# A change to a kernel

A Trainium2 kernel in raw Bass. Each change is traced through the code before it is run; then its result is given, and at the end why.

## The inputs

From the reference program:

~~~python
D_MODEL = 2048
BATCH = 1
SEQ = 512
DEPTH = 1
GRID_W = 64
CTX_LEN = 256
DIFF_HEADS = 8
DIFF_HALF = 64
DIFF_VDIM = 2 * DIFF_HALF
DIFF_W = DIFF_HEADS * DIFF_VDIM
MLSTM_HEADS = 8
MLSTM_DHEAD = 128
ML_W = MLSTM_HEADS * MLSTM_DHEAD
MLSTM_CONV = 5
MLSTM_CHUNK = 64
N_GATES = 4
MIX_W = DIFF_W + ML_W
IN_SPLITS = (DIFF_W, 2 * DIFF_W, 3 * DIFF_W, 3 * DIFF_W + 2 * ML_W,
             3 * DIFF_W + 3 * ML_W, 3 * DIFF_W + 4 * ML_W)
IN_COLS = 3 * DIFF_W + 4 * ML_W + N_GATES * MLSTM_HEADS
Q_BLOCK = 128
ROPE_BASE = 10000.0
PEER_HEADS = 8
PEER_NKEYS = 128
PEER_EXPERTS = PEER_NKEYS * PEER_NKEYS
PEER_DQ = 256
PEER_TOPK = 16
PEER_TOKEN_BLOCK = 128
DEEPNORM_ALPHA = (2.0 * DEPTH) ** 0.25
DEEPNORM_BETA = (8.0 * DEPTH) ** -0.25
LN_EPS = 1e-5
RMS_EPS = 1e-6
kernel_name = 'hybrid_diffattn_mlstm_peer_dit'
_drawn_inputs = setup_inputs
def setup_inputs(seed: int = 0) -> dict:
    key = jax.random.key(seed)
    ks = jax.random.split(key, 26)
    f32 = jnp.float32
    D, L, H = D_MODEL, DEPTH, MLSTM_HEADS
    def nrm(k, shape, s):
        return s * jax.random.normal(k, shape, f32)
    fgate_bias = jnp.linspace(3.0, 6.0, H, dtype=f32)
    gate_b = jnp.stack([nrm(ks[10], (L, H), 0.1),
                        fgate_bias + nrm(ks[11], (L, H), 0.1),
                        nrm(ks[12], (L, H), 0.1),
                        fgate_bias + nrm(ks[13], (L, H), 0.1)], axis=1)
    return {
        'x': nrm(ks[0], (BATCH, SEQ, D), 1.0),
        'c': nrm(ks[1], (BATCH, D), 1.0),
        'ctx': nrm(ks[2], (BATCH, CTX_LEN, D), 1.0),
        'c_ctx': nrm(ks[3], (D,), 1.0),
        'w_ada': nrm(ks[4], (L, D, 6 * D), 0.5 * D ** -0.5),
        'b_ada': nrm(ks[5], (L, 6 * D), 0.02),
        'w_in': nrm(ks[6], (L, D, IN_COLS), D ** -0.5),
        'conv_w': nrm(ks[7], (L, MLSTM_CONV, 2 * ML_W), MLSTM_CONV ** -0.5),
        'conv_b': nrm(ks[8], (L, 2 * ML_W), 0.02),
        'gate_b': gate_b,
        'diff_lambda': nrm(ks[9], (L, 4, DIFF_HALF), 0.1),
        'diff_norm_g': 1.0 + nrm(ks[14], (L, DIFF_VDIM), 0.02),
        'mlstm_norm_g': 1.0 + nrm(ks[15], (L, MLSTM_DHEAD), 0.02),
        'w_out': nrm(ks[16], (L, MIX_W, D), DEEPNORM_BETA * MIX_W ** -0.5),
        'ln1_g': 1.0 + nrm(ks[17], (L, D), 0.02),
        'ln1_b': nrm(ks[18], (L, D), 0.02),
        'ln2_g': 1.0 + nrm(ks[19], (L, D), 0.02),
        'ln2_b': nrm(ks[20], (L, D), 0.02),
        'peer_wq': nrm(ks[21], (L, D, PEER_HEADS * PEER_DQ), D ** -0.5),
        'peer_keys': nrm(ks[22], (L, 2, PEER_HEADS, PEER_NKEYS, PEER_DQ // 2), (PEER_DQ // 2) ** -0.5),
        'peer_u': nrm(ks[23], (L, PEER_EXPERTS, D), D ** -0.5),
        'peer_v': nrm(ks[24], (L, PEER_EXPERTS, D), DEEPNORM_BETA * (PEER_HEADS * PEER_TOPK) ** -0.5),
    }
def setup_inputs(seed=0):
    import zlib
    import numpy as np
    out = dict(_drawn_inputs(seed))
    spreads = {}
    factors = {'ctx': 3.04,
     'b_ada': 5.445,
     'conv_w': 3.541,
     'conv_b': 8.0,
     'diff_lambda': 8.0,
     'diff_norm_g': 8.0,
     'mlstm_norm_g': 8.0,
     'ln1_g': 2.82,
     'ln1_b': 2.84,
     'ln2_g': 2.919,
     'ln2_b': 2.871,
     'peer_wq': 7.441,
     'peer_keys': 7.458,
     'peer_u': 8.0,
     'peer_v': 7.443}
    for name, (base, spread) in spreads.items():
        noise = np.random.default_rng([zlib.crc32(name.encode()), seed]).standard_normal(out[name].shape)
        drawn = base * np.exp(spread * noise) if base else spread * noise
        out[name] = jnp.asarray(drawn.astype(out[name].dtype))
    for name, factor in factors.items():
        out[name] = (out[name] * factor).astype(out[name].dtype)
    return out
~~~

## The kernel

This version passes the check below. Parts that the changes do not touch are left out, as marked.

~~~python
import numpy as np
from contextlib import ExitStack
import concourse.bass as bass
from concourse import mybir
P = 128
D = 2048
KT = D // P
SEQ, CTX = 512, 256
T = SEQ + CTX
LT, CT = SEQ // P, CTX // P
H = 8
HD = 128
HALF = 64
NGATES = 4
CONV = 5
PAD = CONV // 2
GRID_W = 64
TOPK = 16
# ... lines 19 to 24 left out
CHUNK = 512
# ... lines 26 to 32 stand in the diff
WBUF = 4
QUARTERS = H * NPROJ * 4
NEG = -3.0e38
DT = 3
# ... lines 37 to 41 left out
GC = 16
# ... lines 43 to 49 stand in the diff
    with ExitStack() as top:
        def sb(name, shape, dt=f32, ctx=top):
            return ctx.enter_context(nc.sbuf_tensor(name, shape, dt))
        at = {}
        def sb_at(name, shape, dt=f32, ctx=top):
            at[name] = -(-nc.sbuf_base // 32) * 32
            return sb(name, shape, dt, ctx)
        def over(name, under, shape, dt=f32, skip=0):
            return nc.alloc_sbuf_tensor_at(name, shape, dt, offset=at[under] + skip)
# ... lines 59 to 73 stand in the diff
        colv = sb("colv", [P, 20, H], ctx=phase_a)
        m0b = sb("m0b", [P, 2, H], ctx=phase_a)
        Mrow = sb("Mrow", [H, 2, SEQ], ctx=phase_a)
        s_small = sem("small_loaded")
# ... lines 78 to 100 left out
        R = over("R", "hH", [P, SH_CHUNKS * CHUNK], skip=2 * KT * CHUNK * 4 + KT * P * 4)
        s_hh = sem("inputs_high")
        with b1:
# ... lines 104 to 114 left out
            with nc.Block() as block:
# ... lines 116 to 122 stand in the diff
                    sp.dma_start(lam4[:].rearrange("p a d -> p (a d)"), lamv.partition_broadcast(P)).then_inc(s_small, 16)
                    sp.dma_start(wg[:], wgate.rearrange("(k p) g -> p k g", p=P)).then_inc(s_small, 16)
                    wv = wada.rearrange("(k p) n -> p k n", p=P)
                    sp.dma_start(wr[:, 0, :, :], wv[:, :, 0:CHUNK]).then_inc(s_wa[0], 16)
                    sp.dma_start(wr[:, 1, :, :], wv[:, :, CHUNK:2 * CHUNK]).then_inc(s_wa[1], 16)
                    sp.dma_start(hT[:, :, 0:SEQ], xT.rearrange("(k p) t -> p k t", p=P)).then_inc(s_x, 16)
                    sp.dma_start(hT[:, :, SEQ:T], cxT.rearrange("(k p) t -> p k t", p=P)).then_inc(s_x, 16)
                    wv4 = wada.rearrange("(k p) (n c) -> p k n c", p=P, c=CHUNK)
                    with sp.Fori(1, SH_CHUNKS // 2) as n:
                        for j in range(2):
                            sp.wait_ge(s_ada_pe, 2 * n + j - 1)
                            sp.dma_start(wr[:, j, :, :], wv4[:, :, 2 * n + j, :]).then_inc(s_wa[j], 16)
# ... lines 135 to 138 left out
                def _(act):
# ... lines 140 to 210 left out
        s_tab = sem("tables_loaded")
        pe_qtr, act_evac, pool_w = sem("proj_quarters_summed"), sem("proj_kept"), sem("proj_weights_split")
        ml_stored, at_stored = sem("ml_out_stored"), sem("at_out_stored")
        dve_conv, act_silu = sem("conv_done"), sem("conv_silu_done")
# ... lines 215 to 222 left out
        act_exp, dve_w, pe_t = sem("scores_exp"), sem("weights"), sem("weights_turned")
# ... lines 224 to 238 stand in the diff
            rawc = sb("rawc", [P, CTX + 2 * PAD], ctx=phase_a)
# ... lines 240 to 243 left out
            vaug = sb("vaug", [P, LT + CT, HD + 2], ctx=phase_a)
            kw = sb("kw", [P, 2, CT, HD], ctx=phase_a)
            onesH = sb("onesH", [H, P], ctx=phase_a)
            C0 = sb("C0", [P, 2, HD + 1], ctx=phase_a)
# ... lines 248 to 254 stand in the diff
            gE = over("gE", "G", [H, 2, T], skip=24 * T)
            ones8 = over("ones8", "G", [H, T], skip=32 * T)
# ... lines 257 to 276 left out
            nm = sb("nm", [P, 2], ctx=phase_a)
# ... lines 278 to 283 stand in the diff
            TILE = {k: i for i, k in enumerate(MLK + DFK)}
# ... lines 285 to 290 stand in the diff
                    for g, dst in enumerate((gI[:, 0, :], gF[:, 0, :], gI[:, 1, :], gF[:, 1, :])):
                        sp.dma_start(dst, gts_dram[g * H:(g + 1) * H, :]).then_inc(s_gate_mv, 16)
                    sp.dma_start(rp[:].rearrange("p a t -> p (a t)"), rope).then_inc(s_tab, 16)
                    sp.dma_start(cw[:].rearrange("p a t -> p (a t)"), convw).then_inc(s_tab, 16)
                    sp.dma_start(cb[:], convb).then_inc(s_tab, 16)
                    for b in range(WBUF):
                        sp.dma_start(WR[:, b, :, :], wseq[b]).then_inc(w_loaded[b], 16)
                    def weights(r):
# ... lines 299 to 310 stand in the diff
                    def half(h, kind, j):
                        tile = TILE[kind]
# ... lines 313 to 317 left out
                        for q in (2 * j, 2 * j + 1):
                            pe.wait_ge(pool_w, 4 * NPROJ * h + 4 * tile + q + 1)
# ... lines 320 to 351 left out
                    def st(h, t):
# ... lines 353 to 357 left out
                    def nsum(h, t):
# ... lines 359 to 365 left out
                        bank = 5 if t % 2 == 0 else 3
# ... lines 367 to 373 stand in the diff
                        pe.wait_ge(dve_hn, h + 1)
# ... lines 375 to 396 left out
                    def turn(h, q):
                        pe.wait_ge(dve_w, 4 * h + q + 1)
                        if q == 0:
                            pe.wait_ge(act_v, h + 1)
                        else:
                            pe.wait_ge(dve_pn, 4 * h + q)
# ... lines 403 to 410 stand in the diff
                    def outT(h):
                        pe.wait_ge(dve_an, h + 1)
                        for t in range(LT):
                            last = pe.transpose(PS[:, 6, t * P:(t + 1) * P], on[:, t, :], ident)
                        last.then_inc(pe_o, 1)
                    def stage_a(h):
                        half(h, "dq", 0); m1(h); half(h, "dq", 1); m2(h)
                        half(h, "dk", 0); st(h, 0); st(h, 1); half(h, "dk", 1); st(h, 2); st(h, 3)
                        half(h, "dv", 0); nsum(h, 0); nsum(h, 1); half(h, "dv", 1); nsum(h, 2); nsum(h, 3)
                        m5(h)
                    def stage_b(h, proj):
                        g = h + 1
                        if proj: half(g, "mq", 0)
                        rot(h)
                        if proj: half(g, "mq", 1)
                        scores(h, 0)
                        if proj: half(g, "mk", 0)
                        turn(h, 0); scores(h, 1)
                        if proj: half(g, "mk", 1)
                        pv(h, 0)
                        if proj: half(g, "mv", 0)
                        turn(h, 1); scores(h, 2)
                        if proj: half(g, "mv", 1)
                        pv(h, 1)
# ... lines 435 to 441 stand in the diff
                        half(0, kind, 1)
# ... lines 443 to 458 left out
                def _(act):
# ... lines 460 to 525 left out
                    def exps(h, q):
                        act.wait_ge(dve_max, 4 * h + q + 1)
                        for a in range(2):
                            act.activation(E[:, a, 0:SEQ], PS[:, 3 + a, :], ACT.Exp, scale=HALF ** -0.5, bias=nm[:, a:a + 1],
                                           accum_out=Z[:, 0, a:a + 1])
                            last = act.activation(E[:, a, SEQ:T], PS[:, 5, a * CTX:(a + 1) * CTX], ACT.Exp, scale=HALF ** -0.5,
                                                  bias=nm[:, a:a + 1], accum_out=Z[:, 1, a:a + 1])
# ... lines 533 to 539 left out
                    def stage_b(h, proj):
# ... lines 541 to 550 left out
                        if proj: keep_mv(g)
                        keep_wt(h, 2)
                        exps(h, 3)
# ... lines 554 to 559 stand in the diff
                    act.drain()
                    act.activation(gE[:], gE[:], ACT.Ln, bias=1.0).then_inc(s_lf1, 1)
# ... lines 562 to 573 left out
                def _(pool):
# ... lines 575 to 609 left out
                def _(dve):
# ... lines 611 to 623 left out
                    def ctx_keys(h):
                        dve.tensor_scalar(Mh[:].rearrange("p d t -> p (d t)"), Mrow[:].rearrange("p d t -> p (d t)"),
                                          ident[0:H, bass.ds(h, 1)], None, ALU.mult)
                        dve.wait_ge(pe_m1, h + 1)
                        dve.tensor_copy(vaug[:, LT:LT + CT, 0:HD], PS[:, 7, 0:CTX].rearrange("p (t c) -> p t c", c=HD))
                        for d in range(2):
                            for t in range(CT):
                                last = dve.tensor_scalar(kw[:, d, t, :], PS[:, 7, (2 + t) * P:(3 + t) * P],
                                                         colv[:, 16 + d * CT + t, bass.ds(h, 1)], HD ** -0.5, ALU.mult, ALU.mult)
                        last.then_inc(dve_m1, 1)
                    def decayed_queries(h):
                        dve.wait_ge(act_g, h + 1)
                        for d in range(2):
                            last = dve.tensor_tensor(G[:, d, :], G[:, d, :], mq[:], ALU.mult)
                        last.then_inc(dve_qg, 1)
                    def decayed_scores(h, t):
                        dve.wait_ge(pool_d, 4 * h + t + 1)
# ... lines 641 to 647 stand in the diff
                        dve.scalar_tensor_tensor(sqd[:], src, 1.0, src, ALU.mult, ALU.mult, accum_out=o)
# ... lines 649 to 651 left out
                    def divide(h, t):
# ... lines 653 to 689 left out
                    def maxima(h, q):
                        dve.wait_ge(pe_s, 4 * h + q + 1)
                        dve.tensor_reduce(mx[:, 0:2], PS[:, 3:5, :], AX.X, ALU.max)
                        dve.tensor_reduce(mx[:, 2:4], PS[:, 5, :].rearrange("p (a c) -> p a c", a=2), AX.X, ALU.max)
                        dve.drain()
                        dve.tensor_tensor(nm[:], mx[:, 0:2], mx[:, 2:4], ALU.max)
                        dve.drain()
                        dve.tensor_scalar(nm[:], nm[:], -HALF ** -0.5, None, ALU.mult).then_inc(dve_max, 1)
                    def weights(h, q):
                        dve.wait_ge(act_exp, 4 * h + q + 1)
                        dve.tensor_tensor(rz[:], Z[:, 0, :], Z[:, 1, :], ALU.add)
                        dve.drain()
                        dve.reciprocal(rz[:], rz[:])
                        dve.drain()
                        dve.tensor_tensor(rz[:, 1:2], rz[:, 1:2], neglam[:], ALU.mult)
                        if q:
                            dve.wait_ge(pe_t, 4 * h + q)
                        dve.tensor_scalar(Wt[:], E[:, 0, :], rz[:, 0:1], None, ALU.mult)
                        dve.drain()
# ... lines 709 to 714 stand in the diff
                    def att_norm(h):
# ... lines 716 to 718 left out
                        dve.tensor_tensor(on[:], on[:], ss[:, 1, :].unsqueeze(2).to_broadcast([P, LT, HD]), ALU.mult).then_inc(dve_an, 1)
# ... lines 720 to 750 stand in the diff
                    dve.wait_ge(s_tab, 49)
# ... lines 752 to 791 left out
# ... lines 792 to 816 stand in the diff
# ... lines 817 to 827 left out
        def row_stats(dve, tiles, sem_stat, sem_std, n):
            for t in tiles:
                dve.bn_aggr(mv2[:, t, :], st6[:, t, :, :].rearrange("p a b -> p (a b)"))
            ts = slice(tiles[0], tiles[-1] + 1)
            var = mv2[:, ts, 1:2].rearrange("p a b -> p (a b)")
            mean = mv2[:, ts, 0:1].rearrange("p a b -> p (a b)")
            dve.drain()
            dve.tensor_scalar(rsd[:, ts], var, LN_EPS, None, ALU.add).then_inc(sem_stat, 1)
            dve.wait_ge(sem_std, n)
            dve.reciprocal(rsd[:, ts], rsd[:, ts])
            dve.drain()
            return dve.scalar_tensor_tensor(nmr[:, ts], mean, -1.0, rsd[:, ts], ALU.mult, ALU.mult)
# ... lines 840 to 871 left out
        def dense_gelu(act, n):
            act.wait_ge(s_pa, GROUP * n + GROUP)
# ... lines 874 to 880 stand in the diff
            mixL = over("mixL", "mixT", [P, KT, SEQ], f32r)
# ... lines 882 to 888 stand in the diff
            pairT = over("pairT", "kys", [P, 3, DTOK], skip=4 * GROUP * DTOK)
            h2T = ring[:, 0, :, :]
# ... lines 891 to 917 left out
            keys2 = over("keys2", "kys", [P, 2, GC], skip=4 * GROUP * DTOK + 12 * DTOK)
            yg = carve(0, [P, LT, CHUNK], src=kys[:].rearrange("p a k -> p (a k)"))
# ... lines 920 to 948 stand in the diff
                        if t == 0:
                            sp.dma_start(kys[:].rearrange("p a k -> p (a k)"), keysT).then_inc(s_keys, 16)
                    for j in range(2):
                        sp.dma_start(wqb[:, j, :, :], wq[j]).then_inc(s_wq[j], 16)
                    with sp.Fori(1, PH) as n:
                        for j in range(2):
                            sp.wait_ge(s_qpe, 2 * n + j - 1)
                            sp.dma_start(wqb[:, j, :, :], wq[2 * n + j]).then_inc(s_wq[j], 16)
# ... lines 957 to 970 left out
                    for s in range(2):
# ... lines 972 to 990 stand in the diff
                                    tok, dst = slice(t * P, (t + 1) * P), PS[:, 4 * j + t, :]
                                    for i in range(OUK):
# ... lines 993 to 996 left out
                                last.then_inc(s_ope, 1)
# ... lines 998 to 1091 left out
                def _(act):
# ... lines 1093 to 1101 stand in the diff
                    with act.Fori(1, OUT_CHUNKS) as c:
                        for u in range(OUNITS):
                            out_high(c, u)
                    act.wait_ge(s_stat, 1)
                    act.activation(rsd[:], rsd[:], ACT.Sqrt).then_inc(s_std, 1)
                    def normalise(t):
                        act.activation(x1[:, t, :], x1[:, t, :], ACT.Identity, scale=rsd[:, t:t + 1], bias=nmr[:, t:t + 1]).then_inc(s_z, 1)
                    act.wait_ge(s_nmr, 1)
# ... lines 1110 to 1144 left out
                    with act.Fori(0, GROUNDS) as r:
                        for s in range(2):
                            act.wait_ge(s_gst[s], 16 * r + 1)
                            for c in range(2):
                                for b in range(2):
                                    act.wait_ge(s_gpe, 8 * r + 4 * s + 2 * c + b + 5)
                                    t0 = GC * c + 8 * b
                                    act.activation(GS[:, s, :, t0:t0 + 8], PS[:, 2 + 2 * b:4 + 2 * b, :].rearrange("p a (t i) -> p i (a t)", i=NKEYS),
                                                   ACT.Copy).then_inc(s_gev, 1)
                @block.vector
                def _(dve):
# ... lines 1156 to 1160 left out
                    for _ in range(2):
# ... lines 1162 to 1178 stand in the diff
                    dve.drain()
# ... lines 1180 to 1182 left out
                    with dve.Fori(0, OUT_CHUNKS // 2) as n:
                        for j in range(2):
                            c = 2 * n + j
                            dve.wait_ge(s_ope, OUNITS * c + OUNITS)
# ... lines 1187 to 1271 left out
        s_vh, s_vl = sem("v_high_parts"), sem("v_low_parts")
# ... lines 1273 to 1280 stand in the diff
            Vb = sb("Vb", [P, GROUP, D], ctx=b4)
# ... lines 1282 to 1294 left out
            with nc.Block() as block:
                @block.sync
                def _(sp):
# ... lines 1298 to 1301 left out
                    def turn(n, more):
                        if more:
                            for j in range(GROUP):
                                sp.wait_ge(s_pa, GROUP * n + j + GROUP + 1)
                                u_block(sp, n + 2, j)
                        sp.wait_ge(s_m, n + 1)
                        g_block(n + 1)
                        for c in range(OUT_CHUNKS):
                            sp.wait_ge(s_po, NOUT * n + DT * (c + 1))
                            v_chunk(sp, n + 1, c)
# ... lines 1312 to 1344 left out
                    def turn(n, i, more):
                        v_rows(n, i, 0); v_rows(n, i, 1)
                        if more:
                            stage_in(n + 1, 1 - i)
                            u_rows(n + 1, 1 - i, 0); u_rows(n + 1, 1 - i, 1)
# ... lines 1350 to 1380 left out
                def _(act):
# ... lines 1382 to 1384 left out
                    def turn(n, more, last=False):
                        for c in range(OUT_CHUNKS):
                            v_high(n, c)
                        if more:
                            u_high(act, n + 2, 0)
                        act.wait_ge(s_act, n + 1)
                        act.activation(dots[:], dots[:], ACT.Gelu).then_inc(s_dgelu, 1)
                        if not last:
                            act.wait_ge(s_m, n + 1)
                            dense_gelu(act, n + 1)
                        if more:
                            u_high(act, n + 2, 1)
                    with act.Fori(0, NG - 2) as n:
# ... lines 1398 to 1407 stand in the diff
                        dve.wait_ge(s_vh, OUT_CHUNKS * n + c + 1)
# ... lines 1409 to 1418 left out
                    def add(n, o):
                        part = x1[:, o % DT, chunk[o // DT]]
# ... lines 1421 to 1456 left out
                    with dve.Fori(0, NG - 2) as n:
                        turn(n, True)
# ... lines 1459 to 1465 stand in the diff
                    for t in range(LT):
# ... lines 1467 to 1470 left out
                        dve.drain()
# ... lines 1472 to 1478 stand in the diff
def constants():
    turn = np.zeros((P, P), np.float32)
# ... lines 1481 to 1486 left out
    iota = np.tile(np.arange(P, dtype=np.float32), (P, 1))
# ... lines 1488 to 1493 left out
    return np.concatenate([np.eye(P, dtype=np.float32), turn, iota], 1), rope
def kernel(x, c, ctx, c_ctx, w_ada, b_ada, w_in, conv_w, conv_b, gate_b, diff_lambda, diff_norm_g,
# ... lines 1496 to 1498 left out
    con = np.ascontiguousarray
    w_in = np.asarray(w_in)[0]
    b_ada = np.asarray(b_ada)[0]
    w = w_in[:, :NPROJ * H * HD].reshape(4, QK, P, NPROJ, H, HD)[:, :, :, [3, 4, 5, 6, 0, 1, 2]]
    consts, rope = constants()
# ... lines 1504 to 1510 stand in the diff
        "convb": con(np.asarray(conv_b)[0].reshape(2 * H, HD).T),
# ... lines 1512 to 1527 left out
~~~

## The check

Each version is built for the chip and then run in the instruction-level simulator with its race detector on. The run must end, and the outputs must be finite and agree with the reference within bounds. A version can fail by a data race, a semaphore race, a deadlock, NaN or inf, wrong values, a read of memory that it has not written, or a refusal by the build. The simulator fills memory that was never written with NaN and refuses most reads of bytes that still belong to an earlier tile.

## Change 1, to the kernel above

~~~diff
--- before.py
+++ after.py
@@ -26,7 +26,8 @@
 SH_CHUNKS = 2 * D // CHUNK
 OUK = 2
 OUNITS = KT // OUK
-REST_CHUNKS = 4 * D // CHUNK
+REST = 4 * D // CHUNK
+PIECES = 2 * KT
 OUT_CHUNKS = D // CHUNK
 NPROJ = 7
 QK = KT // 4
@@ -43,7 +44,7 @@
 GCHUNKS = DTOK // GT
 GROUNDS = GCHUNKS // 2
 assert (LT - DT) * NEXP == NG * GROUP
-def program(nc, xT, x, cxT, ccol, wada, bcol, brow, wseq, wgate, gbias, convw, convb, lamv, gcol,
+def program(nc, xT, x, cxT, ccol, wada, bcol, bcolr, wseq, wgate, gbias, convw, convb, lamv, gcol,
             wout, lnv, wq, keysT, peer_u, peer_v, peer_ut, consts, rope, out):
     f32, f32r, u32 = mybir.dt.float32, mybir.dt.float32r, mybir.dt.uint32
     ALU, ACT, AX = mybir.AluOpType, mybir.ActivationFunctionType, mybir.AxisListType
@@ -59,15 +60,15 @@
         def sem(name):
             return top.enter_context(nc.semaphore(name))
         PS = top.enter_context(nc.psum_tensor("PS", [P, 8, 512], f32))
-        cst = sb("cst", [P, 3 * P])
-        ident, rotm, iota = cst[:, 0:P], cst[:, P:2 * P], cst[:, 2 * P:3 * P]
-        iota16 = iota[:, 0:TOPK]
+        cst = sb("cst", [P, 2 * P])
+        ident, rotm = cst[:, 0:P], cst[:, P:2 * P]
         gates_dram = nc.dram_tensor("gates_dram", (GCHUNKS, P, NKEYS * GT), f32, kind="Internal").ap()
         s_passed = sem("gpsimd_waits_passed")
         silc = sb("silc", [P, 2, KT])
         neglam = sb("neglam", [P, 1])
         gains = sb("gains", [P, 2])
         mix_dram = nc.dram_tensor("mix_dram", (D, SEQ), f32, kind="Internal").ap()
+        vec_dram = nc.dram_tensor("vec_dram", (4, D), f32, kind="Internal").ap()
         phase_a = ExitStack()
         hH = sb_at("hH", [P, KT, T], f32r, ctx=phase_a)
         hL = sb("hL", [P, KT, T], f32r, ctx=phase_a)
@@ -116,7 +117,7 @@
                 @block.sync
                 def _(sp):
                     sp.dma_start(cc[:].rearrange("p a k -> p (a k)"), ccol).then_inc(s_small, 16)
-                    sp.dma_start(cst[:], consts).then_inc(s_small, 16)
+                    sp.dma_start(cst[:], consts[:, 0:2 * P]).then_inc(s_small, 16)
                     sp.dma_start(bc[:], bcol).then_inc(s_small, 16)
                     sp.dma_start(gb[:], gbias).then_inc(s_small, 16)
                     sp.dma_start(gains[:], gcol).then_inc(s_small, 16)
@@ -224,15 +225,25 @@
         act_wt, pe_p, dve_pn = sem("weights_kept"), sem("values_summed"), sem("attention_kept")
         dve_as, act_as, dve_an = sem("at_squares"), sem("at_rms"), sem("at_normed")
         pe_o, dve_dout = sem("at_out_turned"), sem("at_out_kept")
+        s_aw = [sem("ada_piece_loaded0"), sem("ada_piece_loaded1")]
+        s_aused = sem("ada_pieces_added")
+        s_acols, s_apT, s_arow = sem("ada_columns_ready"), sem("ada_columns_turned"), sem("ada_rows_kept_and_stored")
+        s_mix = [sem("mixer_output_loaded0"), sem("mixer_output_loaded1")]
+        s_o = [sem(f"out_unit_loaded{i}") for i in range(4)]
         ring = over("ring", "hH", [P, 2, KT, CHUNK])
-        s_wb = [sem("chunk_loaded0"), sem("chunk_loaded1")]
+        ov = wout.rearrange("(k p) (n c) -> p k n c", p=P, c=CHUNK)
+        oR = over("oR", "hH", [P, 4, OUK, CHUNK])
+        def out_unit(sp, c, u):
+            sp.dma_start(oR[:, u % 4, :, :], ov[:, u * OUK:(u + 1) * OUK, c, :]).then_inc(s_o[u % 4], 16)
+        def mix_rows(sp, i, k0, k1):
+            sp.dma_start(mixT[:, k0:k1, :], mix_dram.rearrange("(k p) t -> p k t", p=P)[:, k0:k1, :]).then_inc(s_mix[i], 16)
         with phase_a:
             WR = sb_at("WR", [P, WBUF, QK, P], ctx=phase_a)
             WL = over("WL", "WR", [P, WBUF, QK, P], f32r)
-            WH = sb("WH", [P, WBUF, QK, P], f32r, ctx=phase_a)
+            WH = sb_at("WH", [P, WBUF, QK, P], f32r, ctx=phase_a)
             mst = sb("mst", [P, 2, SEQ], ctx=phase_a)
             rp = sb("rp", [P, 2, SEQ], ctx=phase_a)
-            cw = sb("cw", [P, 2 * H, CONV], ctx=phase_a)
+            cw = sb_at("cw", [P, 2 * H, CONV], ctx=phase_a)
             cb = sb("cb", [P, 2 * H], ctx=phase_a)
             rawq = sb("rawq", [P, SEQ + 2 * PAD], ctx=phase_a)
             rawk = sb("rawk", [P, SEQ + 2 * PAD], ctx=phase_a)
@@ -248,7 +259,7 @@
             Mh = sb("Mh", [H, 2, SEQ], ctx=phase_a)
             G = sb_at("G", [P, 2, SEQ], ctx=phase_a)
             DM = sb("DM", [P, 2, 2, SEQ], ctx=phase_a)
-            SD = sb("SD", [P, 2, LT, SEQ], ctx=phase_a)
+            SD = sb("SD", [P, 2 * 10 * P], ctx=phase_a)
             gI = over("gI", "G", [H, 2, T])
             gF = over("gF", "G", [H, 2, T], skip=8 * T)
             gA = over("gA", "G", [H, 2, T], skip=16 * T)
@@ -278,6 +289,13 @@
             Z = sb("Z", [P, 2, 2], ctx=phase_a)
             rz = sb("rz", [P, 2], ctx=phase_a)
             on = sb("on", [P, LT, HD], ctx=phase_a)
+            AW = sb("AW", [P, 2, CHUNK], ctx=phase_a)
+            acc = sb("acc", [P, 2, CHUNK], ctx=phase_a)
+            colR = sb("colR", [P, 4 * REST], ctx=phase_a)
+            ones1 = sb("ones1", [P, 1], ctx=phase_a)
+            bcR = over("bcR", "cw", [P, 4 * REST])
+            rowR = over("rowR", "WH", [4 * REST, P])
+            mixT = over("mixT0", "hH", [P, KT, SEQ], skip=8 * KT * CHUNK)
             MLK, DFK = ("mq", "mk", "mv", "mo"), ("dq", "dk", "dv")
             HAS_CTX = {"mk", "mv", "dk", "dv"}
             BANK = {"mq": 0, "mk": 1, "mv": 0, "mo": 1, "dq": 0, "dk": 1, "dv": 0}
@@ -285,6 +303,9 @@
             CTXBANK = 2
             def spans(d, st):
                 return (st * P, SEQ) if d == 0 else (0, (st + 1) * P)
+            def sd(d, st, t0, t1):
+                base = 10 * P * d + P * (sum(LT - i for i in range(st)) - st if d == 0 else sum(i + 1 for i in range(st)))
+                return SD[:, base + t0:base + t1]
             with nc.Block() as block:
                 @block.sync
                 def _(sp):
@@ -299,12 +320,36 @@
                         for b in range(WBUF):
                             sp.wait_ge(pe_qtr, WBUF * r + b - WBUF + 1)
                             sp.dma_start(WR[:, b, :, :], wseq[WBUF * r + b]).then_inc(w_loaded[b], 16)
-                    with sp.Fori(1, QUARTERS // WBUF) as r:
+                    wv4 = wada.rearrange("(k p) (n c) -> p k n c", p=P, c=CHUNK)
+                    def ada_piece(h, i):
+                        sp.wait_ge(s_aused, PIECES * h + i + 1)
+                        sp.dma_start(AW[:, i % 2, :], wv4[:, i % KT, SH_CHUNKS + 2 * h + i // KT, :]).then_inc(s_aw[i % 2], 16)
+                    SPREAD = (0, 4, 7, 11, 17, 21, 26, 32)
+                    for r in range(1, 4):
                         weights(r)
-                    wv = wada.rearrange("(k p) (n c) -> p k n c", p=P, c=CHUNK)
+                    with sp.Fori(0, H - 1) as h:
+                        for r in range(NPROJ):
+                            weights(NPROJ * h + r + 4)
+                            for i in range(SPREAD[r], SPREAD[r + 1]):
+                                ada_piece(h, i)
+                    for r in range(3):
+                        weights(NPROJ * (H - 1) + r + 4)
+                        for i in range(SPREAD[r], SPREAD[r + 1]):
+                            ada_piece(H - 1, i)
+                    sp.wait_ge(dve_conv, 2 * H)
+                    sp.dma_start(bcR[:], bcolr).then_inc(s_tab, 16)
                     sp.wait_ge(pe_qtr, QUARTERS)
-                    for j in range(2):
-                        sp.dma_start(ring[:, j, :, :], wv[:, :, SH_CHUNKS + j, :]).then_inc(s_wb[j], 16)
+                    for i in range(SPREAD[3], PIECES):
+                        ada_piece(H - 1, i)
+                    sp.wait_ge(ml_stored, 16 * (H - 1) + 1)
+                    sp.wait_ge(at_stored, 16 * (H - 1) + 1)
+                    mix_rows(sp, 0, 0, H - 1)
+                    mix_rows(sp, 0, H, 2 * H - 1)
+                    for u in range(4):
+                        out_unit(sp, 0, u)
+                    sp.wait_ge(s_arow, 1)
+                    sp.dma_start(vec_dram.rearrange("a (q c) -> (a q) c", c=P), rowR[:]).then_inc(s_arow, 16)
+                    sp.wait_ge(s_arow, 1 + 16)
                 @block.tensor
                 def _(pe):
                     B = lambda i: PS[:, i, :]
@@ -367,7 +412,7 @@
                         for d in range(2):
                             o = PS[:, bank, 256 * d:256 * d + HD + 1]
                             for n, s in enumerate(range(0, t + 1) if d == 0 else range(t, LT)):
-                                pe.matmul(o, SD[:, d, s, t * P:(t + 1) * P], vaug[:, s, 0:HD + 1], start=(n == 0), stop=False)
+                                pe.matmul(o, sd(d, s, t * P, (t + 1) * P), vaug[:, s, 0:HD + 1], start=(n == 0), stop=False)
                             last = pe.matmul(o, G[:, d, t * P:(t + 1) * P], C0[:, d, :], start=False, stop=True)
                         last.then_inc(pe_n, 1)
                     def m5(h):
@@ -403,8 +448,14 @@
                         for t in range(LT + CT):
                             last = pe.transpose(PS[:, 6 + t // 4, (t % 4) * P:(t % 4 + 1) * P], Wt[:, t * P:(t + 1) * P], ident)
                         last.then_inc(pe_t, 1)
+                    def ada_columns(h, a):
+                        pe.wait_ge(s_aused, PIECES * h + KT * a + KT + 2)
+                        for q in range(CHUNK // P):
+                            pe.matmul(PS[:, 7, 384 + q:385 + q], acc[:, a, q * P:(q + 1) * P], ones1[:], start=True, stop=True)
                     def pv(h, q):
                         pe.wait_ge(act_wt, 4 * h + q + 1)
+                        if q in (0, LT - 1):
+                            ada_columns(h, q // (LT - 1))
                         for t in range(LT + CT):
                             last = pe.matmul(PS[:, 7, 256:384], WT[:, t, :], V[:, t, :], start=(t == 0), stop=(t == LT + CT - 1))
                         last.then_inc(pe_p, 1)
@@ -435,7 +486,11 @@
                         if proj: half(g, "mo", 0)
                         turn(h, 2); scores(h, 3)
                         if proj: half(g, "mo", 1)
-                        pv(h, 2); turn(h, 3); pv(h, 3); outT(h)
+                        pv(h, 2); turn(h, 3); pv(h, 3)
+                        if not proj:
+                            pe.wait_ge(s_acols, 1)
+                            pe.transpose(PS[0:4 * REST, 0, 0:P], colR[:], ident).then_inc(s_apT, 1)
+                        outT(h)
                     pe.wait_ge(s_tab, 48 + 1)
                     for kind in MLK:
                         half(0, kind, 0)
@@ -554,6 +609,9 @@
                         if proj: silu_k(g); keep_mo(g)
                         keep_wt(h, 3)
                         rms(1, dve_as, h + 1, act_as)
+                        if not proj:
+                            act.wait_ge(s_apT, 1)
+                            act.activation(rowR[:], PS[0:4 * REST, 0, 0:P], ACT.Copy).then_inc(s_arow, 1)
                         store(h, 1, at_stored)
                     act.wait_ge(s_abs, 1)
                     act.activation(gE[:], gE[:], ACT.Exp, scale=-1.0)
@@ -641,7 +699,7 @@
                         dve.wait_ge(pe_st, 4 * h + t + 1)
                         for d in range(2):
                             l0, l1 = spans(d, t)
-                            last = dve.scalar_tensor_tensor(SD[:, d, t, l0:l1], PS[:, 6 + t % 2, l0:l1], HD ** -0.5, DM[:, t % 2, d, l0:l1],
+                            last = dve.scalar_tensor_tensor(sd(d, t, l0, l1), PS[:, 6 + t % 2, l0:l1], HD ** -0.5, DM[:, t % 2, d, l0:l1],
                                                             ALU.mult, ALU.mult)
                         last.then_inc(dve_sd, 1)
                     def squares(o, src):
@@ -709,6 +767,8 @@
                         dve.scalar_tensor_tensor(Wt[:], E[:, 1, :], rz[:, 1:2], Wt[:], ALU.mult, ALU.add).then_inc(dve_w, 1)
                     def keep_att(h, q):
                         dve.wait_ge(pe_p, 4 * h + q + 1)
+                        if q in (0, LT - 1):
+                            dve.tensor_copy(colR[:, bass.ds(8 * h + 4 * (q // (LT - 1)), 4)], PS[:, 7, 384:388])
                         dve.tensor_copy(on[:, q, :], PS[:, 7, 256:384]).then_inc(dve_pn, 1)
                         dve.drain()
                         squares(ss[:, 1, q:q + 1], on[:, q, :])
@@ -720,31 +780,48 @@
                         dve.wait_ge(pe_o, h + 1)
                         dve.wait_ge(at_stored, 16 * h + 1)
                         dve.tensor_scalar(mst[:, 1, :], PS[:, 6, :], gains[:, 0:1], None, ALU.mult).then_inc(dve_dout, 1)
+                    def ada(h, a, k0, k1):
+                        for k in range(k0, k1):
+                            i = KT * a + k
+                            dve.drain()
+                            dve.wait_ge(s_aw[i % 2], 16 * (KT * h + i // 2) + 16)
+                            if k == 0:
+                                dve.tensor_scalar(acc[:, a, :], AW[:, i % 2, :], silc[:, 0, k:k + 1], None, ALU.mult).then_inc(s_aused, 1)
+                            else:
+                                dve.scalar_tensor_tensor(acc[:, a, :], AW[:, i % 2, :], silc[:, 0, k:k + 1], acc[:, a, :],
+                                                         ALU.mult, ALU.add).then_inc(s_aused, 1)
                     def stage_a(h):
-                        ctx_keys(h); decayed_queries(h)
+                        ctx_keys(h); ada(h, 0, 0, 2); decayed_queries(h); ada(h, 0, 2, 4)
                         for t in range(LT):
-                            decayed_scores(h, t)
+                            decayed_scores(h, t); ada(h, 0, t + 4, t + 5)
                         for t in range(LT):
-                            divide(h, t)
+                            divide(h, t); ada(h, 0, 2 * t + 8, 2 * t + 10)
                         ml_norm(h)
                     def stage_b(h, proj):
                         g = h + 1
-                        rope_qk(h); maxima(h, 0)
+                        rope_qk(h); maxima(h, 0); ada(h, 1, 0, 2)
                         if proj: conv_q(g)
-                        weights(h, 0); maxima(h, 1); weights(h, 1); keep_att(h, 0)
+                        weights(h, 0); maxima(h, 1); ada(h, 1, 2, 5); weights(h, 1); ada(h, 1, 5, 7); keep_att(h, 0)
                         if proj: conv_k(g)
-                        maxima(h, 2); weights(h, 2); keep_att(h, 1)
-                        maxima(h, 3); weights(h, 3); keep_att(h, 2); keep_att(h, 3)
+                        ada(h, 1, 7, 9); maxima(h, 2); ada(h, 1, 9, 12); weights(h, 2); ada(h, 1, 12, 13); keep_att(h, 1)
+                        maxima(h, 3); ada(h, 1, 13, KT); weights(h, 3); keep_att(h, 2); keep_att(h, 3)
+                        if not proj:
+                            dve.wait_ge(s_tab, 48 + 1 + 16)
+                            dve.drain()
+                            dve.tensor_tensor(colR[:], colR[:], bcR[:], ALU.add).then_inc(s_acols, 1)
                         att_norm(h)
                     for pad in (rawq[:, 0:PAD], rawq[:, PAD + SEQ:], rawk[:, 0:PAD], rawk[:, PAD + SEQ:], rawc[:, 0:PAD], rawc[:, PAD + CTX:]):
                         dve.memset(pad, 0.0)
                     dve.memset(vaug[:, :, HD:HD + 2], 1.0)
                     dve.memset(onesH[:], 1.0)
+                    dve.memset(ones1[:], 1.0)
                     dve.memset(qz[HALF:P, 0, :], 0.0)
                     dve.memset(qz[0:HALF, 1, :], 0.0)
                     dve.drain().then_inc(s_tab, 1)
                     for s in (ml_stored, at_stored):
                         dve.drain().then_inc(s, 1)
+                    for _ in range(2):
+                        dve.drain().then_inc(s_aused, 1)
                     dve.memset(ones8[:], 1.0)
                     dve.wait_ge(s_gate_mv, 64)
                     dve.scalar_tensor_tensor(gE[:], gF[:], -1.0, gF[:], ALU.mult, ALU.max).then_inc(s_abs, 1)
@@ -792,25 +869,26 @@
                     stage_b(H - 1, False)
         sb_at("ring_place", [P, 2, KT, CHUNK])
         assert at["ring_place"] == at["hH"]
-        mixT = sb_at("mixT", [P, KT, SEQ])
+        sb_at("mixT", [P, KT, SEQ])
+        assert at["mixT"] == at["hH"] + 8 * KT * CHUNK
         x1 = sb_at("x1", [P, LT, D])
         x1_dram = nc.dram_tensor("x1_dram", (SEQ, D), f32, kind="Internal").ap()
         vecs = sb_at("vecs", [P, 4, D])
         lng = sb_at("lng", [P, 2, D])
         eidx = sb("eidx", [P, NG, GROUP], u32)
         gate = sb("gate", [P, NG, GROUP])
+        iota = sb("iota", [P, P])[:, :]
+        iota16 = iota[:, 0:TOPK]
         st6 = sb("st6", [P, LT, 4, 6])
         mv2 = sb("mv2", [P, LT, 2])
         rsd = sb("rsd", [P, LT])
         nmr = sb("nmr", [P, LT])
         h2 = mixT[:].rearrange("p k t -> p (k t)").rearrange("p (t d) -> p t d", t=LT)
-        s_mix, s_mh = sem("mixer_output_loaded"), sem("mixer_output_high")
-        s_o = [sem(f"out_unit_loaded{i}") for i in range(4)]
+        s_mh = sem("mixer_output_high")
         s_oh, s_ol, s_ope = sem("out_unit_high"), sem("out_unit_low"), sem("out_units_multiplied")
         s_nmr, s_z, s_zused, s_x1 = sem("ln_stats_final"), sem("rows_normalised"), sem("normalised_rows_used"), sem("residual_ready")
         s_ld3, s_x3 = sem("vectors_loaded"), sem("residual_and_ln1_loaded")
-        s_rep = sem("silu_spread3")
-        s_cpe, s_cev = sem("chunk_summed"), sem("chunk_kept")
+        s_cev = sem("chunk_kept")
         s_keys = sem("keys_loaded")
         s_wq = [sem("query_weights_loaded0"), sem("query_weights_loaded1")]
         s_stat, s_std = sem("ln_stats"), sem("ln_std")
@@ -874,7 +952,6 @@
             act.activation(gl[:], PS[:, 0:GROUP, 0:DTOK], ACT.Gelu).then_inc(s_ge, 1)
         b3 = ExitStack()
         with b3:
-            oR = over("oR", "ring_place", [P, 4, OUK, CHUNK])
             oL = over("oL", "ring_place", [P, 4, OUK, CHUNK], f32r)
             oH = over("oH", "ring_place", [P, 4, OUK, CHUNK], f32r, skip=4 * OUK * CHUNK * 4)
             mixH = over("mixH", "ring_place", [P, KT, SEQ], f32r, skip=KT * CHUNK * 4)
@@ -882,7 +959,6 @@
             wqb = sb_at("wqb", [P, 2, KT, P], ctx=b3)
             kys = sb_at("kys", [P, 2 * PH, NKEYS], ctx=b3)
             gl = over("gl", "kys", [P, GROUP, DTOK])
-            silB = wqb[:, 0, :, :]
             O2 = over("O2", "lng", [P, 2, GC, P])
             W1 = over("W1", "wqb", [P, 2, GC, P])
             GS = over("GS", "x1", [P, 2, NKEYS, GT])
@@ -920,29 +996,24 @@
             with nc.Block() as block:
                 @block.sync
                 def _(sp):
-                    wv = wada.rearrange("(k p) (n c) -> p k n c", p=P, c=CHUNK)
-                    ov = wout.rearrange("(k p) (n c) -> p k n c", p=P, c=CHUNK)
-                    for i in range(4):
-                        sp.dma_start(vecs[:, i, :], brow[i:i + 1, :].partition_broadcast(P)).then_inc(s_ld3, 16)
-                    sp.dma_start(mixT[:], mix_dram.rearrange("(k p) t -> p k t", p=P)).then_inc(s_mix, 16)
-                    with sp.Fori(1, REST_CHUNKS // 2) as n:
-                        for j in range(2):
-                            sp.wait_ge(s_cpe, 2 * n + j - 1)
-                            sp.dma_start(ring[:, j, :, :], wv[:, :, SH_CHUNKS + 2 * n + j, :]).then_inc(s_wb[j], 16)
+                    mix_rows(sp, 1, H - 1, H)
+                    mix_rows(sp, 1, 2 * H - 1, 2 * H)
+                    def vector(i):
+                        sp.dma_start(vecs[:, i, :], vec_dram[i:i + 1, :].partition_broadcast(P)).then_inc(s_ld3, 16)
+                    vector(0)
                     sp.dma_start(x1[:], x.rearrange("(t p) d -> p t d", p=P)).then_inc(s_x3, 16)
+                    for u in range(4, OUNITS):
+                        sp.wait_ge(s_ope, u - 3)
+                        out_unit(sp, 0, u)
+                    for i in range(1, 4):
+                        vector(i)
                     for i in range(2):
                         sp.dma_start(lng[:, i, :], lnv[i:i + 1, :].partition_broadcast(P)).then_inc(s_x3, 16)
-                    def out_unit(c, u):
-                        sp.dma_start(oR[:, u % 4, :, :], ov[:, u * OUK:(u + 1) * OUK, c, :]).then_inc(s_o[u % 4], 16)
-                    sp.wait_ge(s_cpe, REST_CHUNKS - 1)
-                    for u in range(OUNITS):
-                        if u >= 4:
-                            sp.wait_ge(s_ope, u - 3)
-                        out_unit(0, u)
+                    sp.dma_start(iota, consts[:, 2 * P:3 * P]).then_inc(s_x3, 16)
                     with sp.Fori(1, OUT_CHUNKS) as c:
                         for u in range(OUNITS):
                             sp.wait_ge(s_ope, OUNITS * c + u - 3)
-                            out_unit(c, u)
+                            out_unit(sp, c, u)
                     for t in range(LT):
                         sp.wait_ge(s_x1, t + 1)
                         sp.dma_start(x1_dram[t * P:(t + 1) * P, :], x1[:, t, :]).then_inc(s_spill, 16)
@@ -972,19 +1043,10 @@
                         sp.wait_ge(s_gst[s], 16 * GROUNDS + 1)
                 @block.tensor
                 def _(pe):
-                    pe.wait_ge(s_rep, 1)
-                    with pe.Fori(0, REST_CHUNKS // 2) as n:
-                        for j in range(2):
-                            pe.wait_ge(s_wb[j], 16 * n + 16)
-                            pe.wait_ge(s_cev, 2 * n + j + 1)
-                            for k in range(KT):
-                                last = pe.matmul(PS[:, j, :], silB[:, k, :], ring[:, j, k, :], start=(k == 0), stop=(k == KT - 1))
-                            last.then_inc(s_cpe, 1)
-                    pe.wait_ge(s_cev, REST_CHUNKS + 2)
                     with pe.Fori(0, OUT_CHUNKS // 2) as n:
                         for j in range(2):
                             c = 2 * n + j
-                            pe.wait_ge(s_cev, c + REST_CHUNKS + 1)
+                            pe.wait_ge(s_cev, c + 1)
                             for u in range(OUNITS):
                                 pe.wait_ge(s_ol, OUNITS * c + u + 1)
                                 for t in range(LT):
@@ -1093,9 +1155,11 @@
                     def out_high(c, u):
                         act.wait_ge(s_o[u % 4], 16 * (2 * c + u // 4) + 16)
                         act.activation(oH[:, u % 4, :, :], oR[:, u % 4, :, :], ACT.Copy).then_inc(s_oh, 1)
-                    act.wait_ge(s_mix, 16)
-                    act.wait_ge(s_cpe, REST_CHUNKS)
                     for u in range(OUNITS):
+                        if u == 0:
+                            act.wait_ge(s_mix[0], 32)
+                        elif u == H // OUK - 1:
+                            act.wait_ge(s_mix[1], 32)
                         ks = slice(u * OUK, (u + 1) * OUK)
                         act.activation(mixH[:, ks, :], mixT[:, ks, :], ACT.Copy).then_inc(s_mh, 1)
                         out_high(0, u)
@@ -1162,17 +1226,9 @@
                         dve.drain().then_inc(s_gev, 1)
                     for _ in range(4):
                         dve.drain().then_inc(s_gpe, 1)
-                    dve.tensor_copy(silB, silc[:, 0, :].unsqueeze(2).to_broadcast([P, KT, P])).then_inc(s_rep, 1)
-                    dve.wait_ge(s_ld3, 4 * 16)
-                    vflat = vecs[:].rearrange("p a d -> p (a d)")
-                    with dve.Fori(0, REST_CHUNKS // 2) as n:
-                        for j in range(2):
-                            dve.wait_ge(s_cpe, 2 * n + j + 1)
-                            part = vflat[:, bass.ds((2 * n + j) * CHUNK, CHUNK)]
-                            dve.tensor_tensor(part, PS[:, j, :], part, ALU.add).then_inc(s_cev, 1)
-                    dve.drain()
+                    dve.wait_ge(s_ld3, 64)
+                    dve.wait_ge(s_x3, 16 * 4)
                     dve.tensor_scalar(vecs[:, 2, :], vecs[:, 2, :], 1.0, None, ALU.add)
-                    dve.wait_ge(s_x3, 16 * 3)
                     tmp = kys[:].rearrange("p a k -> p (a k)")
                     dve.drain()
                     dve.tensor_tensor(tmp, lng[:, 1, :], vecs[:, 2, :], ALU.mult)
@@ -1273,8 +1329,7 @@
         s_po, s_m, s_add = sem("dense_outputs"), sem("dense_gated"), sem("dense_added")
         s_gdone = sem("sums_done")
         s_ln4, s_back = sem("ln2_loaded"), [sem(f"residual_back{t}") for t in range(LT)]
-        s_nmr4, s_z4, s_gained = sem("ln2_stats_final"), sem("ln2_rows_normalised"), sem("ln2_rows_gained")
-        s_stat4, s_std4 = sem("ln2_stats"), sem("ln2_std")
+        s_gained = sem("ln2_rows_gained")
         s_y, s_out = sem("rows_finished"), sem("rows_stored")
         with b4:
             Ub = lng
@@ -1398,10 +1453,10 @@
                         turn(n, True)
                     turn(NG - 2, False); turn(NG - 1, False, True)
                     for t in range(LT):
-                        act.wait_ge(s_stat4, t + 1)
-                        act.activation(rsd[:, t:t + 1], rsd[:, t:t + 1], ACT.Sqrt).then_inc(s_std4, 1)
-                        act.wait_ge(s_nmr4, t + 1)
-                        act.activation(h2[:, t, :], h2[:, t, :], ACT.Identity, scale=rsd[:, t:t + 1], bias=nmr[:, t:t + 1]).then_inc(s_z4, 1)
+                        act.wait_ge(s_stat, t + 2)
+                        act.activation(rsd[:, t:t + 1], rsd[:, t:t + 1], ACT.Sqrt).then_inc(s_std, 1)
+                        act.wait_ge(s_nmr, t + 2)
+                        act.activation(h2[:, t, :], h2[:, t, :], ACT.Identity, scale=rsd[:, t:t + 1], bias=nmr[:, t:t + 1]).then_inc(s_z, 1)
                 @block.vector
                 def _(dve):
                     def v_low(n, c):
@@ -1459,7 +1514,7 @@
                     turn(NG - 2, False); turn(NG - 1, False)
                     dve.drain().then_inc(s_gdone, 1)
                     def gained(t):
-                        dve.wait_ge(s_z4, t + 1)
+                        dve.wait_ge(s_z, LT + t + 1)
                         if t == 0:
                             dve.wait_ge(s_ln4, 32)
                         dve.tensor_tensor(h2[:, t, :], h2[:, t, :], lng[:, 0, :], ALU.mult).then_inc(s_gained, 1)
@@ -1472,7 +1527,7 @@
                         for i in range(4):
                             dve.bn_stats(st6[:, t, i, :], h2[:, t, i * 512:(i + 1) * 512])
                         dve.drain()
-                        row_stats(dve, [t], s_stat4, s_std4, t + 1).then_inc(s_nmr4, 1)
+                        row_stats(dve, [t], s_stat, s_std, t + 2).then_inc(s_nmr, 1)
                         if t:
                             gained(t - 1)
                     gained(LT - 1)
@@ -1504,7 +1559,7 @@
     arrays = {
         "xT": con(np.asarray(x)[0].T), "x": con(np.asarray(x)[0]), "cxT": con(np.asarray(ctx)[0].T),
         "ccol": con(np.concatenate([np.asarray(c)[0].reshape(KT, P).T, np.asarray(c_ctx).reshape(KT, P).T], 1)),
-        "wada": con(np.asarray(w_ada)[0]), "bcol": con(b_ada[:2 * D].reshape(2 * KT, P).T), "brow": con(b_ada[2 * D:].reshape(4, D)),
+        "wada": con(np.asarray(w_ada)[0]), "bcol": con(b_ada[:2 * D].reshape(2 * KT, P).T), "bcolr": con(b_ada[2 * D:].reshape(4 * KT, P).T),
         "wseq": con(w.transpose(4, 3, 0, 2, 1, 5).reshape(QUARTERS, P, QK, P)),
         "wgate": con(w_in[:, 7 * H * HD:]), "gbias": con(np.asarray(gate_b)[0].reshape(NGATES * H, 1)),
         "convw": con(np.asarray(conv_w)[0].reshape(CONV, 2 * H, HD).transpose(2, 1, 0).reshape(P, 2 * H * CONV)),
~~~

### Trace

1. Hunks in order.
 - Constants: `REST` = 16, `PIECES` = 32. The `brow` input becomes `bcolr`.
 - `cst` shrinks to 2P. `vec_dram` is new and the `cst` load is cut to match.
 - New semaphores: `s_aw`, `s_aused`, `s_acols`, `s_apT`, `s_arow`, `s_mix[2]`. `s_o` and `oR` move earlier.
 - `SD` is packed. New buffers are `AW`, `acc`, `colR`, `ones1`; overlays are `bcR` (on `cw`), `rowR` (on `WH`) and `mixT0` (on `hH`).
 - sync: weight rounds are interleaved with ada pieces, followed by a tail of preloads.
 - PE: `sd`, `ada_columns` into bank 7 columns 384:388, and a transpose into bank 0.
 - ACT: `rowR`. DVE: `ada`, the `colR` copy, the bias add.
 - b3: the old chunk loop goes, `iota` is loaded there, and the `s_cev`, `s_x3`, `s_mix` counts change. b4: `s_stat`, `s_std`, `s_nmr`, `s_z` are reused.

2. Weight rounds. Previously 1..55. Now 1..3, then 7h+r+4 for h 0..6 gives 4..52, then 53, 54, 55. All are covered once, in order.

3. Piece ring. Piece g = 32h+i waits `s_aused` >= g+1, and two drains seed the count, so pieces up to g-2 are consumed and slot g%2 is free. g=0 needs 1, g=1 needs 2, g=255 needs 256 = 2+254. DVE waits `s_aw[i%2]` >= 16*(16h+i//2)+16, sixteen per slot per head. Each slot has its own semaphore, as the Trainium skill's DMA page asks. The `ada` ranges are 0-2, 2-4, 4..7, 8-16 for a=0 and 0-2, 2-5, 5-7, 7-9, 9-12, 12-13, 13-16 for a=1: sixteen each.

4. Can the single sync queue deadlock between weights and pieces? Stage A of head h:
 - Round 7h+4 (dq), then pieces 0..3; piece 3 needs 0 and 1 consumed after `ctx_keys`, which needs only `half(dq,0)` and m1.
 - Round 7h+5 (dk), then 4..6; piece 6 needs 4, consumed after `decayed_scores(h,0)`, which needs `half(dk,0)`.
 - Round 7h+6 (dv), then 7..10; piece 10 needs 8, consumed after `divide(h,0)`, which needs `half(dv,0)`.
 - Round 7h+7 (next mq), then 11..16; piece 16 needs 14, after `divide(h,3)`.

 Stage B:
 - Round +8 (mk) waits for mq, finished before `scores(h,0)`; DVE wants piece 17 only after `maxima(h,0)`. Piece 20 needs 18, after `scores(h,1)`, itself after `half(mk,0)`.
 - Round +9 (mv): piece 25 needs 23, after `keep_att(h,0)`, whose `pv(h,0)` precedes mv.
 - Round +10 (mo): piece 31 needs 29, after `maxima(h,3)`, which needs `half(mo,0)`.

 No cycle. For the last head, pieces 11 on wait for `pe_qtr` 224, and `half(dv,1)` does not need piece 11.

5. `acc` reuse. `pv(h,0)` reads `acc[:,0]` after `s_aused` 32h+18, and `pv(h,3)` reads `acc[:,1]` after 32h+34. Head h+1 rewrites them after `keep_att(h,·)` has waited for `pe_p`. The ALU chain has a drain before every piece. Ordered.

6. Bank 7. `ada_columns` sits after the `act_wt` wait, at the spot where pv already began writing. Each column is a closed start/stop group. The Trainium skill's PSUM page says start clears bits over bank × quadrants but not data, so 384:388 survives pv's own start. DVE copies it after `pe_p` and before the copy that raises `dve_pn`; `turn(h,1)` waits for that. After q=3 the next writer is m1, whose guard is left out; the same guard had to cover the existing read of 256:384.

7. Column meaning. colR column 8h+4a+q is column block 4(2h+a)+q of 128. The transpose gives `rowR` 64×128, matching `vec_dram` (4,2048) as (64,128), and `bcolr` is (64,128).T. Bank 0's last users were dv (act_v awaited in turn) and possibly rot. `rowR` lies on `WH`, whose readers precede the transpose on PE. `bcR` is 256 bytes inside the 320 of `cw`, loaded after `dve_conv` 16. `s_tab` 65 cannot disturb the 49 waiters, since convs come after them.

8. Packed `SD`. d=0: st=0 0..4P, st=1 3P+P..7P, st=2 5P+2P..9P, st=3 6P+3P..10P. d=1: 10P plus 0..P, P..3P, 3P..6P, 6P..10P. Exactly 20P, and the nsum reads stay within written spans.

9. What else stands on the old `SD` size? Gate overlays sit on `G`: gE at 24T = 18432 bytes for 6144, `ones8` at 24576 for 3072, ending at 27648. G+DM+SD was 28672 and is now 4096+8192+10240 = 22528. So gE's tail and `ones8` reach 5120 bytes past `SD` on partitions 0..7. Is anything persistent there? `qz` zeros are set by memset just before `dve.memset(ones8[:], 1.0)` and would be damaged if `qz` lies there. The allocations following `SD` are left out, so this stays open; scratch written later by the same chains would be harmless.

10. Preloads. `mixT0` covers hH+65536..98304, the end of hL (49152 each). sync has waited `pe_qtr` 224, so the projections are finished with hH and hL. `ml_stored` and `at_stored` 113 mean heads 0..6; the printed `at_stored` guard keeps store 7 from starting earlier. `oR` fills the first 16384 bytes of hH. The addresses are asserted equal later.

11. b3 order. DVE now waits `s_ld3` 64 and `s_x3` 64, and sync issues vectors 1..3 only after `s_ope` 4. PE needs `s_ol`, whose producer is left out; DVE's loop opens by waiting for all eight units of `s_ope`, so DVE is not that producer there. `s_cev`: the old total REST+2 shows two seeds, so c+1 replaces c+17 exactly. `s_mix[1]` is awaited at u=3, which holds k=7; k=15 follows.

12. `iota` is loaded before DVE's `s_x3` 64 wait; later users follow DVE. Any earlier use is left out. b4 counts: s_stat, s_std, s_nmr start at 1 and s_z at 4, so t+2 and LT+t+1 fit.

13. Space: phase A grows by 4096+4096+256+32-6144-512 = 1824 bytes; the total cannot be formed.

14. The counts, ring and queue order close. The riskiest new access is `ones8`/gE past the smaller `SD`, which no printed line shows hitting live data. The riskiest in the new pipeline is `AW`, closed by `sp.wait_ge(s_aused, PIECES * h + i + 1)`. The forecast is a pass, with wrong values from step 9 as the main alternative.

Verdict before the run: it passes the check (chance of passing: 66 in 100).

### Result

The version passed the check. It also gave the right result on a Trainium2 chip.

## Why change 1 passed

A near version failed with a data race:

~~~text
PsumBankConflict: PSUM bank conflict (core 0): DVE READ(PS) and the earlier PE WRITE(PS) both use PSUM bank 2, partitions 0-31, and nothing orders them: the earlier instruction is PE instruction #903 and engine DVE is only synchronized with PE instructions through #855.
Prior Instruction I-1906 :  PE Matmult out=[dt.float32@PS_set+1024:[[4096, 128], [1, 256]]] in=[dt.float32r@hH_set+5888:[[12288, 128], [1, 256]], dt.float32r@WL_346_set+896:[[2048, 128], [1, 128]]] start_tensor_calc=False stop_tensor_calc=False tile_size=(128, 128) tile_position=(0, 0)  update:S[proj_quarters_summed]++1
[cut]
~~~

From that version to this one (the hunks that bear on the fault; 6 others are left out):

~~~diff
--- before.py
+++ after.py
@@ -449,6 +449,12 @@
                             last = pe.transpose(PS[:, 6 + t // 4, (t % 4) * P:(t % 4 + 1) * P], Wt[:, t * P:(t + 1) * P], ident)
                         last.then_inc(pe_t, 1)
+                    def ada_columns(h, a):
+                        pe.wait_ge(s_aused, PIECES * h + KT * a + KT + 2)
+                        for q in range(CHUNK // P):
+                            pe.matmul(PS[:, 7, 384 + q:385 + q], acc[:, a, q * P:(q + 1) * P], ones1[:], start=True, stop=True)
                     def pv(h, q):
                         pe.wait_ge(act_wt, 4 * h + q + 1)
+                        if q in (0, LT - 1):
+                            ada_columns(h, q // (LT - 1))
                         for t in range(LT + CT):
                             last = pe.matmul(PS[:, 7, 256:384], WT[:, t, :], V[:, t, :], start=(t == 0), stop=(t == LT + CT - 1))
@@ -459,10 +465,4 @@
                             last = pe.transpose(PS[:, 6, t * P:(t + 1) * P], on[:, t, :], ident)
                         last.then_inc(pe_o, 1)
-                    def ada_columns(h, a):
-                        pe.wait_ge(s_aused, PIECES * h + KT * a + KT + 2)
-                        pe.wait_ge(s_akept, 2 * h + a + 1)
-                        for q in range(CHUNK // P):
-                            last = pe.matmul(PS[:, 2, CTX + 4 * a + q:CTX + 4 * a + q + 1], acc[:, a, q * P:(q + 1) * P], ones1[:], start=True, stop=True)
-                        last.then_inc(s_asum, 1)
                     def stage_a(h):
                         half(h, "dq", 0); m1(h); half(h, "dq", 1); m2(h)
@@ -476,5 +476,4 @@
                         if proj: half(g, "mq", 1)
                         scores(h, 0)
-                        ada_columns(h, 0)
                         if proj: half(g, "mk", 0)
                         turn(h, 0); scores(h, 1)
@@ -769,4 +768,6 @@
                     def keep_att(h, q):
                         dve.wait_ge(pe_p, 4 * h + q + 1)
+                        if q in (0, LT - 1):
+                            dve.tensor_copy(colR[:, bass.ds(8 * h + 4 * (q // (LT - 1)), 4)], PS[:, 7, 384:388])
                         dve.tensor_copy(on[:, q, :], PS[:, 7, 256:384]).then_inc(dve_pn, 1)
                         dve.drain()
@@ -792,7 +791,4 @@
                                 dve.scalar_tensor_tensor(acc[:, a, :], AW[:, i % 2, :], silc[:, 0, k:k + 1], acc[:, a, :],
                                                          ALU.mult, ALU.add).then_inc(s_aused, 1)
-                    def ada_keep(h, a):
-                        dve.wait_ge(s_asum, 2 * h + a + 3)
-                        dve.tensor_copy(colR[:, bass.ds(8 * h + 4 * a, 4)], PS[:, 2, CTX + 4 * a:CTX + 4 * a + 4]).then_inc(s_akept, 1)
                     def stage_a(h):
                         ctx_keys(h); ada(h, 0, 0, 2); decayed_queries(h); ada(h, 0, 2, 4)
@@ -806,14 +802,12 @@
                         rope_qk(h); maxima(h, 0); ada(h, 1, 0, 2)
                         if proj: conv_q(g)
-                        weights(h, 0); ada_keep(h, 0); maxima(h, 1); ada(h, 1, 2, 5); weights(h, 1); ada(h, 1, 5, 7); keep_att(h, 0)
+                        weights(h, 0); maxima(h, 1); ada(h, 1, 2, 5); weights(h, 1); ada(h, 1, 5, 7); keep_att(h, 0)
                         if proj: conv_k(g)
                         ada(h, 1, 7, 9); maxima(h, 2); ada(h, 1, 9, 12); weights(h, 2); ada(h, 1, 12, 13); keep_att(h, 1)
-                        maxima(h, 3); ada(h, 1, 13, KT); weights(h, 3); keep_att(h, 2)
-                        ada_keep(h, 1)
+                        maxima(h, 3); ada(h, 1, 13, KT); weights(h, 3); keep_att(h, 2); keep_att(h, 3)
                         if not proj:
                             dve.wait_ge(s_tab, 48 + 1 + 16)
                             dve.drain()
                             dve.tensor_tensor(colR[:], colR[:], bcR[:], ALU.add).then_inc(s_acols, 1)
-                        keep_att(h, 3)
                         att_norm(h)
                     for pad in (rawq[:, 0:PAD], rawq[:, PAD + SEQ:], rawk[:, 0:PAD], rawk[:, PAD + SEQ:], rawc[:, 0:PAD], rawc[:, PAD + CTX:]):
~~~

The four column sums per half head need PSUM space that no other engine is using. `ada_columns` writes `PS[:, 7, 384 + q:385 + q]` after `pe.wait_ge(act_wt, 4 * h + q + 1)`, just before `pv` writes columns 256:384. DVE copies 384:388 after `pe_p` and before the copy that increments `dve_pn`. `turn(h, 1)`, the next writer of bank 7, waits for `dve_pn`. After q = 3, `outT` has `pe.wait_ge(dve_an, h + 1)`, so PE cannot reach the next head first.

The near version put the sums in bank 2 from column `CTX`, and `ada_keep` waited only for `s_asum`. PE went straight on to `half(g, "mk", 0)`, whose context part also uses bank 2 (`CTXBANK = 2`). The printed write, PE #903, covers columns 0:256 of that bank with `hH` columns 512 to 767 of k = 7, the end of a first half; DVE was synchronized only through #855. The read is likely that of `ada_keep(h, 0)`, since the message does not name the head or the read's columns.

The rule comes from the message and the Trainium skill's PSUM page: PE and DVE must be ordered per bank and quadrant, even where the columns are disjoint.

The trace in hindsight. The forecast was right. Step 6 decided it, with `act_wt`, `pe_p` and `dve_pn` around bank 7. Its last part named the next writer of bank 7 after q = 3 rightly, m1 of the next head (`outT` writes bank 6), but left the order to an unprinted guard, although a printed wait settles it: `outT` has `pe.wait_ge(dve_an, h + 1)`, and DVE reaches `dve_an` only after `keep_att(h, 3)`. The other recounted numbers hold, among them 224 quarters, 20P, 5120 and 1824 bytes. Step 9 rested on left-out allocations; the result shows that gE's tail and `ones8`, 5120 bytes past `SD`, spoil no result in the check or the chip run. Step 11 left the producer of `s_ol` open; the run ended, so that order does not deadlock. Step 12's earlier uses of `iota` and step 13's space total also rested on left-out lines, and the pass settles both.

To carry over. When small results move into spare columns of a PSUM bank, check the next writer of the whole bank on the other engine, and find the wait that holds it until the read has finished. Disjoint columns do not separate two engines.
